# A change to a kernel

A Trainium2 kernel in Tile. Each change is traced through the code before it is run; then its result is given, and at the end why.

## The inputs

From the reference program:

~~~python
D_MODEL = 2048
BATCH = 1
SEQ = 128
DEPTH = 1
DEC_BATCH = 1
DEC_SEQ = 512
PAST_LEN = 128
GRID_W = 64
D_MIX = D_MODEL
D_CONV = D_MIX // 2
D_RNN = D_MIX - D_CONV
D_IN = 2 * D_CONV + 2 * D_RNN
CONV_W = 31
LRU_CONV_W = 4
LRU_BLOCKS = 16
LRU_BLK = D_RNN // LRU_BLOCKS
LRU_C = 8.0
N_KEYS = 128
N_EXPERTS = N_KEYS * N_KEYS
PEER_HEADS = 8
PEER_TOPK = 16
D_KEY = 128
TOKEN_BLOCK = 128
ALPHA = (2.0 * DEPTH) ** 0.25
BETA = (8.0 * DEPTH) ** -0.25
kernel_name = "hymba_conformer_rglru_peer_step"
_first_inputs = setup_inputs
_narrow_inputs = setup_inputs
~~~

The reference program's inputs, by name, type and shape:

~~~text
x_prompt: float32 [1, 128, 2048]
x_sample: float32 [1, 512, 2048]
state_rglru: float32 [1, 1, 2, 1024]
c: float32 [1, 2048]
c_ctx: float32 [2048]
w_ada: float32 [1, 2048, 12288]
b_ada: float32 [1, 12288]
w_in: float32 [1, 2048, 4096]
conv_w: float32 [1, 31, 1024]
conv_b: float32 [1, 1024]
conv_ln_g: float32 [1, 1024]
conv_ln_b: float32 [1, 1024]
lru_conv_w: float32 [1, 4, 1024]
lru_conv_b: float32 [1, 1024]
lru_wa: float32 [1, 2, 16, 64, 64]
lru_ba: float32 [1, 2, 1024]
lru_wx: float32 [1, 2, 16, 64, 64]
lru_bx: float32 [1, 2, 1024]
lru_lam: float32 [1, 2, 1024]
w_out: float32 [1, 2048, 2048]
ln1_g: float32 [1, 2048]
ln1_b: float32 [1, 2048]
w_query: float32 [1, 2048, 2048]
sub_keys: float32 [1, 8, 2, 128, 128]
peer_u: float32 [1, 16384, 2048]
peer_v: float32 [1, 16384, 2048]
ln2_g: float32 [1, 2048]
ln2_b: float32 [1, 2048]
~~~

## The kernel

This version passes the check below. Parts that the changes do not touch are left out, as marked.

~~~python
from contextlib import ExitStack
import concourse.bass as bass
import concourse.tile as tile
from concourse import mybir
from concourse._compat import with_exitstack
F32 = mybir.dt.float32
F32R = mybir.dt.float32r
U32 = mybir.dt.uint32
AF = mybir.ActivationFunctionType
ALU = mybir.AluOpType
AX = mybir.AxisListType
D = 2048
KT = 16
NB_TOK = 256
NA_TOK = 384
NG2 = 64
ND = 512 - NG2
NT = 5
GAP = 143
W = 655
ALPHA = 2.0 ** 0.25
EPS = 1e-6
PSUM = bass.MemoryType.PSUM
DRAM = bass.MemoryType.DRAM
P_CONVW, P_CONVB, P_CLG, P_CLB, P_LCW, P_LCB, P_BA, P_BX, P_LAM, P_H0 = 0, 31, 32, 33, 34, 38, 39, 41, 43, 45
NPAR = 47
@with_exitstack
def layer_kernel(ctx: ExitStack, tc: tile.TileContext, i: dict, y_p: bass.AP, y_s: bass.AP, st_o: bass.AP):
    nc = tc.nc
    V, S, G, T, Q = nc.vector, nc.scalar, nc.gpsimd, nc.tensor, nc.sync
    def pool(stack, name, bufs=1, **kw):
        return stack.enter_context(tc.tile_pool(name=name, bufs=bufs, **kw))
    dram = pool(ctx, "dram", space=DRAM)
    x1_d = dram.tile([NT * 128, D], F32, name="x1_d")
    u2_d = [dram.tile([128, D], F32, name=f"u2_d{t}") for t in range(2)]
    NBLK_T = ND // 32
    g_d = [dram.tile([128, 128, 32], F32, name=f"g_d{b}") for b in range(NBLK_T)]
    mod_d = {s: dram.tile([2, D], F32, name=f"mod_d{s}") for s in (2, 3, 4, 5)}
    const = pool(ctx, "const")
    ident = const.tile([128, 128], F32, name="ident")
    iota = const.tile([128, 128], F32, name="iota")
    Q.dma_start(ident, i["consts"][:, 0:128])
    Q.dma_start(iota, i["consts"][:, 128:256])
    par = const.tile([128, 8, NPAR], F32, name="par")
    Q.dma_start(par, i["par"])
    neghalf = const.tile([128, 1], F32, name="neghalf")
    V.memset(neghalf, -0.5)
    ones = const.tile([128, 128], F32, name="ones")
    V.memset(ones, 1.0 / 1024.0)
    sp4 = const.tile([128, 8, 2], F32, name="sp4")
    sp8n = const.tile([128, 8, 2], F32, name="sp8n")
    hla = pool(ctx, "hla", 2)
    w_p = pool(ctx, "w", 2)
    def split(raw, eng=None):
        n = raw.shape[1:]
        hi = w_p.tile([128, *n], F32R, name="whi", tag="whi")
        lo = w_p.tile([128, *n], F32R, name="wlo", tag="wlo")
        S.copy(hi, raw)
        (eng or V).tensor_tensor(lo, raw, hi.bitcast(F32), op=ALU.subtract)
        return hi, lo
    more = []
    def load_w(src):
        p = w_p
        if more:
            more.append(more.pop(0))
            p = more[0]
        raw = p.tile([128, *src.shape[1:]], F32, name="wraw", tag="wraw", bufs=3)
        Q.dma_start(raw, src)
        return raw
    marks = []
    def mm3(out, ah, al, bh, bl, first, last):
        T.matmul(out, ah, bh, start=first, stop=False)
        T.matmul(out, ah, bl, start=False, stop=False)
        return T.matmul(out, al, bh, start=False, stop=last)
    def ln_stats(p, x):
        n = x.shape[0]
        st = p.tile([128, 4, 6], F32, name="bst", tag="bst", bufs=2)[0:n]
        for q in range(4):
            V.bn_stats(st[:, q, :], x[:, q * 512:(q + 1) * 512])
        mv = p.tile([128, 2], F32, name="bmv", tag="bmv", bufs=2)[0:n]
        V.bn_aggr(mv, st)
        r = p.tile([128, 1], F32, name="rstd", tag="rstd", bufs=3)[0:n]
        V.tensor_scalar(r, mv[:, 1:2], EPS, None, op0=ALU.add)
        G.tensor_tensor(r, r, neghalf[0:n], op=ALU.pow)
        return mv[:, 0:1], r
    es_ps = ExitStack()
    ps_ada = pool(es_ps, "ps_ada", 1, space=PSUM)
    ps_mm = pool(es_ps, "ps_mm", 5, space=PSUM)
    ps_tp = pool(es_ps, "ps_tp", 2, space=PSUM)
    es_hlb = ExitStack()
    hlb = pool(es_hlb, "hlb", 2)
    es_y = ExitStack()
    ybig = pool(es_y, "ybig", 1)
    def tp_bank():
        return ps_tp.tile([128, 512], F32, name="tp", tag="tp")
    def mm_bank():
        return ps_mm.tile([128, 512], F32, name="mm", tag="mm")
    ccs = const.tile([128, KT, 2], F32, name="ccs")
    sT = const.tile([128, KT, 32], F32, name="sT")
    Q.dma_start(ccs, i["cc"])
    V.memset(sT, 0.0)
    sgc = const.tile([128, KT, 2], F32, name="sgc")
    S.activation(sgc, ccs, AF.Sigmoid)
    V.tensor_tensor(sT[:, :, 0:2], sgc, ccs, op=ALU.mult)
    modT = {s: const.tile([128, KT, 2], F32, name=f"modT{s}") for s in (0, 1)}
    def ada_finish(bank, s):
        ba = const.tile([128, 512], F32, name="ba", tag="ba", bufs=1)
        Q.dma_start(ba, i["b_ada"][:, s, :])
        mrow = const.tile([128, 512], F32, name="mrow", tag="mrow", bufs=1)
        V.tensor_tensor(mrow, bank, ba, op=ALU.add)
        if s in (1, 4):
            V.tensor_scalar(mrow, mrow, 1.0, None, op0=ALU.add)
        if s in (0, 1):
            tp = tp_bank()
            for b in range(4):
                T.transpose(tp[:, b * 128:(b + 1) * 128], mrow[:, b * 128:(b + 1) * 128], ident)
            V.tensor_copy(
                modT[s].rearrange("p (j b) g -> p b j g", b=4),
                tp.rearrange("p (b j r) -> p b j r", b=4, j=4)[:, :, :, 0:2],
            )
        else:
            for j in range(4):
                Q.dma_start(mod_d[s][:, j * 512:(j + 1) * 512], mrow[32 * j:32 * j + 2, :])
    w_ada = i["w_ada"]
    def ada_gen(s, p):
        bank = ps_ada.tile([128, 512], F32, name="adab", tag="adab")
        for kt in range(KT):
            was = []
            for h in range(2):
                wa = p.tile([128, 1024], F32, name="wa", tag="wa")
                Q.dma_start(wa, w_ada[kt * 128:(kt + 1) * 128, s * 2048 + h * 1024:s * 2048 + (h + 1) * 1024])
                was.append(wa)
            for j in range(4):
                T.matmul(
                    bank[32 * j:32 * j + 32, :],
                    sT[:, kt, :],
                    was[j // 2][:, (j % 2) * 512:(j % 2 + 1) * 512],
                    start=(kt == 0),
                    stop=(kt == KT - 1),
                    tile_position=(0, 32 * j),
                )
            yield
        ada_finish(bank, s)
        yield
    uhi_b = hlb.tile([128, KT, NB_TOK], F32R, name="uhi_b", tag="hlb")
    ulo_b = hlb.tile([128, KT, NB_TOK], F32R, name="ulo_b", tag="hlb")
    uhi_a = hla.tile([128, KT, ND], F32R, name="uhi_a", tag="hla")
    ulo_a = hla.tile([128, KT, ND], F32R, name="ulo_a", tag="hla")
    with ExitStack() as es:
        adp = pool(es, "ada0", 4)
        xp = pool(es, "xp", 2)
        xnT = ybig.tile([128, KT, 640], F32, name="xnT", tag="ybig")
        for t in range(NT):
            x = xp.tile([128, D], F32, name="x", tag="x")
            if t == 0:
                Q.dma_start(x, i["x_prompt"][0])
            else:
                Q.dma_start(x, i["x_sample"][0, (t - 1) * 128:t * 128])
                for n, c0 in (("er", 0), ("ec", 1024)):
                    e = xp.tile([128, 1024], F32, name="pos", tag="pos", bufs=1)
                    for h in range(2):
                        Q.dma_start(e[h * 64:(h + 1) * 64], i["ec"] if n == "ec" else i["er"][2 * (t - 1) + h:2 * (t - 1) + h + 1].broadcast_to([64, 1024]))
                    V.tensor_tensor(x[:, c0:c0 + 1024], x[:, c0:c0 + 1024], e, op=ALU.add)
            mu, rs = ln_stats(xp, x)
            xn = x
            V.tensor_scalar(xn, x, mu, rs, op0=ALU.subtract, op1=ALU.mult)
            for q in range(4):
                tp = tp_bank()
                for b in range(4):
                    k = 4 * q + b
                    T.transpose(tp[:, b * 128:(b + 1) * 128], xn[:, k * 128:(k + 1) * 128], ident)
                S.copy(xnT[:, 4 * q:4 * q + 4, t * 128:(t + 1) * 128], tp.rearrange("p (b n) -> p b n", b=4))
        for s in (1, 0):
            for _ in ada_gen(s, adp):
                pass
        sc, sh = modT[1], modT[0]
        for k in range(KT):
            V.tensor_scalar(xnT[:, k, 0:128], xnT[:, k, 0:128], sc[:, k, 0:1], sh[:, k, 0:1], op0=ALU.mult, op1=ALU.add)
            V.tensor_scalar(xnT[:, k, 128:640], xnT[:, k, 128:640], sc[:, k, 1:2], sh[:, k, 1:2], op0=ALU.mult, op1=ALU.add)
            S.copy(uhi_b[:, k, :], xnT[:, k, 0:256])
            S.copy(uhi_a[:, k, 0:NA_TOK], xnT[:, k, 256:640])
            V.tensor_tensor(ulo_b[:, k, :], xnT[:, k, 0:256], uhi_b[:, k, :].bitcast(F32), op=ALU.subtract)
            V.tensor_tensor(ulo_a[:, k, 0:NA_TOK], xnT[:, k, 256:640], uhi_a[:, k, 0:NA_TOK].bitcast(F32), op=ALU.subtract)
    def proj(src, mt, hl):
        hi_b, lo_b, hi_a, lo_a = hl
# ... lines 186 to 201 left out
    def gapped(ap, off):
        b = ap[:, off:off + 2 * GAP].rearrange("p (a n) -> p a n", n=GAP)[:, :, 0:128]
        a = ap[:, off + GAP + 128:off + GAP + 512]
        return b, a
    def two(ap):
        return ap.rearrange("p (a n) -> p a n", n=128)
    with ExitStack() as es:
        ada_p = pool(es, "ada1", 2)
        tmp = pool(es, "tmp", 11)
        wgp = pool(es, "wgp", 1)
        ybuf = ybig.tile([128, KT, W], F32, name="ybuf", tag="ybig")
        ns = const.tile([128, 16], F32, name="ns")
        def tt(name):
            return tmp.tile([128, 688], F32, name=name, tag="tmp")
        adas = [g for s in (2, 4, 3, 5) for g in [ada_gen(s, ada_p)]]
        def ada_step(n):
            for _ in range(n):
                while adas:
                    try:
                        next(adas[0])
                        break
                    except StopIteration:
                        adas.pop(0)
        lam = par[:, :, P_LAM:P_LAM + 2]
        sm = [const.tile([128, 8, 2], F32, name=f"sm{n}") for n in range(4)]
        V.tensor_scalar(sm[0], lam, -1.0, None, op0=ALU.mult)
        V.tensor_tensor(sm[1], lam, sm[0], op=ALU.min)
        S.activation(sm[1], sm[1], AF.Exp)
        V.tensor_scalar(sm[2], sm[1], 2.0, None, op0=ALU.add)
        V.reciprocal(sm[2], sm[2])
        V.tensor_tensor(sm[1], sm[1], sm[2], op=ALU.mult)
        V.tensor_tensor(sm[2], sm[1], sm[1], op=ALU.mult)
        V.memset(sm[3], 1.0 / 19.0)
        for n in range(8, -1, -1):
            V.tensor_tensor(sm[3], sm[3], sm[2], op=ALU.mult)
            V.tensor_scalar(sm[3], sm[3], 1.0 / (2 * n + 1), None, op0=ALU.add)
        V.tensor_tensor(sm[3], sm[3], sm[1], op=ALU.mult)
        V.tensor_scalar(sm[0], sm[0], 0.0, 4.0, op0=ALU.max, op1=ALU.mult)
        V.scalar_tensor_tensor(sp4, sm[3], 8.0, sm[0], op0=ALU.mult, op1=ALU.add)
        V.tensor_scalar(sp8n, sp4, -2.0, None, op0=ALU.mult)
        u1 = (uhi_b, ulo_b, uhi_a, ulo_a)
        for c in range(8):
# ... lines 244 to 248 left out
            pb, pa = proj(i["w_in"], c, u1)
            ada_step(3 if c < 4 else 2)
            z = tt("z")
            zb, za = gapped(z, 15)
# ... lines 253 to 257 left out
            co = ybuf[:, c, :]
            V.tensor_scalar(co, z[:, 0:W], par[:, c, 0:1], par[:, c, P_CONVB:P_CONVB + 1], op0=ALU.mult, op1=ALU.add)
            for k in range(1, 31):
                V.scalar_tensor_tensor(co, z[:, k:k + W], par[:, c, k:k + 1], co, op0=ALU.mult, op1=ALU.add)
            if c == 1:
                csum = tt("csum")[:, 0:W]
# ... lines 264 to 267 left out
        def ch_mean(src):
            banks = [tp_bank(), tp_bank()]
            for b, (o, n) in zip(banks, halves):
                T.matmul(b[:, 0:n], ones, src[:, o:o + n], start=True, stop=True)
            return banks
        def conv_norm():
            banks = ch_mean(csum)
            for c in range(8):
                for b, (o, n) in zip(banks, halves):
# ... lines 277 to 318 left out
        def rnn(c):
            xr = xrs.pop(c)
            wg = wgp.tile([128, 4, 128], F32, name="wg", tag="wg")
# ... lines 322 to 332 left out
            for d in range(2):
                th = tt("th")[:, 0:W]
                S.activation(th, gates[2 * d], AF.Tanh, scale=sp4[:, c, d:d + 1])
                ths.append(th)
            for d in range(2):
                S.activation(gates[2 * d], gates[2 * d], AF.Exp, scale=sp8n[:, c, d:d + 1])
            sqs_ = []
            for d in range(2):
                sq = tt("sq")[:, 0:W]
                S.activation(sq, ths[d], AF.Sqrt)
                sqs_.append(sq)
            hs = []
            for d in range(2):
                e0, ix, th, sq = gates[2 * d], gates[2 * d + 1], ths[d], sqs_[d]
                V.tensor_scalar(e0, e0, 0.5, 0.5, op0=ALU.mult, op1=ALU.add)
                V.scalar_tensor_tensor(th, th, 1.0, e0, op0=ALU.add, op1=ALU.mult)
                V.scalar_tensor_tensor(th, th, -2.0, e0, op0=ALU.add, op1=ALU.mult)
                G.tensor_tensor(ix, ix, xr, op=ALU.mult)
                V.tensor_tensor(sq, sq, th, op=ALU.mult)
                V.tensor_scalar(th, th, -2.0, -1.0, op0=ALU.mult, op1=ALU.add)
                V.scalar_tensor_tensor(ix, sq, -2.0, ix, op0=ALU.mult, op1=ALU.mult)
                h0 = par[:, c, P_H0 + d:P_H0 + d + 1]
                if d == 0:
                    V.tensor_tensor_scan(sq[:, 0:128], th[:, 0:128], ix[:, 0:128], 0.0, ALU.mult, ALU.add)
                    V.tensor_tensor_scan(sq[:, GAP:W], th[:, GAP:W], ix[:, GAP:W], h0, ALU.mult, ALU.add)
                    V.tensor_copy(ns[:, c:c + 1], sq[:, 127:128])
                else:
                    V.tensor_tensor_scan(sq[:, 127::-1], th[:, 127::-1], ix[:, 127::-1], 0.0, ALU.mult, ALU.add)
                    V.tensor_tensor_scan(sq[:, W - 1:GAP - 1:-1], th[:, W - 1:GAP - 1:-1], ix[:, W - 1:GAP - 1:-1], h0, ALU.mult, ALU.add)
                    V.tensor_copy(ns[:, 8 + c:9 + c], sq[:, 0:1])
                hs.append(sq)
            for o, n in ((0, 128), (GAP, 512)):
                (V if c == 7 else G).tensor_tensor(hs[0][:, o:o + n], hs[0][:, o:o + n], hs[1][:, o:o + n], op=ALU.add)
            pb, pa = proj(i["w_in"], 16 + c, u1)
            ada_step(2)
# ... lines 368 to 372 left out
            for o, n in ((0, 128), (GAP, 512)):
                V.tensor_tensor(yr[:, o:o + n], hs[0][:, o:o + n], tg[:, o:o + n], op=ALU.mult)
        rnn_in(0)
        for c in range(8):
            if c < 7:
                rnn_in(c + 1)
            rnn(c)
            if c == 0:
                conv_norm()
        ada_step(1000)
        tp = tp_bank()
        T.transpose(tp[0:16, 0:128], ns, ident)
        nso = const.tile([16, 128], F32, name="nso")
        V.tensor_copy(nso, tp[0:16, 0:128])
        Q.dma_start(st_o.rearrange("a b d (c p) -> (a b d c) p", p=128), nso)
        yhi_b = hlb.tile([128, KT, NB_TOK], F32R, name="yhi_b", tag="hlb")
        ylo_b = hlb.tile([128, KT, NB_TOK], F32R, name="ylo_b", tag="hlb")
        yhi_a = hla.tile([128, KT, ND], F32R, name="yhi_a", tag="hla")
        ylo_a = hla.tile([128, KT, ND], F32R, name="ylo_a", tag="hla")
        for k in range(KT):
            yb, ya = (ybuf[:, k, 0:2 * GAP].rearrange("p (a n) -> p a n", n=GAP)[:, :, 0:128], ybuf[:, k, GAP + 128:W])
            S.copy(two(yhi_b[:, k, :]), yb)
            S.copy(yhi_a[:, k, 0:NA_TOK], ya)
            V.tensor_tensor(two(ylo_b[:, k, :]), yb, two(yhi_b[:, k, :].bitcast(F32)), op=ALU.subtract)
            V.tensor_tensor(ylo_a[:, k, 0:NA_TOK], ya, yhi_a[:, k, 0:NA_TOK].bitcast(F32), op=ALU.subtract)
    es_y.close()
    rout = pool(ctx, "rout", 1, side="right")
    ids = rout.tile([128, 2, 128], U32, name="ids")
    gts = rout.tile([128, NT, 128], F32, name="gts")
    ij = rout.tile([128, NT - 1, 2, 128], F32, name="ij")
    es_r = ExitStack()
    rp = pool(es_r, "rp", 1, side="right")
    es_c = ExitStack()
    cp = pool(es_c, "cp", 1, side="right")
    es_cb = ExitStack()
    cpb = pool(es_cb, "cpb", 1, side="right")
    x1 = [(cpb if t < 2 else cp).tile([128, D], F32, name=f"x1_{t}") for t in range(NT)]
    def load_x(t):
        if t == 0:
            Q.dma_start(x1[0], i["x_prompt"][0])
            return
        Q.dma_start(x1[t], i["x_sample"][0, (t - 1) * 128:t * 128])
        for n, c0 in (("er", 0), ("ec", 1024)):
            e = cp.tile([128, 1024], F32, name="bc", tag="bc", bufs=2)
            for h in range(2):
                hs = slice(h * 64, (h + 1) * 64)
                Q.dma_start(e[hs], i["ec"] if n == "ec" else i["er"][2 * (t - 1) + h:2 * (t - 1) + h + 1].broadcast_to([64, 1024]))
            G.tensor_tensor(x1[t][:, c0:c0 + 1024], x1[t][:, c0:c0 + 1024], e, op=ALU.add)
    rr = [0]
    def alt(pattern):
        rr[0] += 1
        return pattern[rr[0] % len(pattern)]
    def w_out(yh, yl, ts, pattern, ngs, rate=0.0):
        for ng in ngs:
            cs = slice(ng * 512, (ng + 1) * 512)
            g1b = {}
            for g in sorted({min(t, 1) for t in ts}):
                g1b[g] = cp.tile([128, 512], F32, name="g1b", tag="g1b", bufs=2)
                Q.dma_start(g1b[g], mod_d[2][g:g + 1, cs].broadcast_to([128, 512]))
            banks = [mm_bank() for _ in ts]
            for kq in range(8):
                raw = load_w(i["w_out"][kq * 256:(kq + 1) * 256, cs].rearrange("(k p) n -> p k n", p=128))
                wh, wl = split(raw, alt(pattern))
                for kk in range(2):
                    k = 2 * kq + kk
                    for n in range(len(ts)):
                        sl = slice(n * 128, (n + 1) * 128)
                        mk = mm3(banks[n], yh[:, k, sl], yl[:, k, sl], wh[:, kk, :], wl[:, kk, :], k == 0, k == KT - 1)
                if rate:
                    marks.append(mk)
                    pace(rate)
            for n, t in enumerate(ts):
                if ng == 0:
                    load_x(t)
                tm = cp.tile([128, 512], F32, name="tm", tag="tm", bufs=1)
                V.tensor_tensor(tm, banks[n], g1b[min(t, 1)], op=ALU.mult)
                V.scalar_tensor_tensor(x1[t][:, cs], x1[t][:, cs], ALPHA, tm, op0=ALU.mult, op1=ALU.add)
    def norm(p, x):
        mu, rs = ln_stats(p, x)
        nm = p.tile([128, 1], F32, name="nm", tag="nm", bufs=2)
        V.tensor_scalar(nm, mu, rs, -1.0, op0=ALU.mult, op1=ALU.mult)
        S.activation(x, x, AF.Identity, scale=rs, bias=nm)
    def affine(x, g, b):
        for h in range(2):
            cs = slice(h * 1024, (h + 1) * 1024)
            gt_ = cp.tile([128, 1024], F32, name="bc", tag="bc", bufs=2)
            Q.dma_start(gt_, g[:, cs].broadcast_to([128, 1024]))
            bt_ = cp.tile([128, 1024], F32, name="bc", tag="bc", bufs=2)
            Q.dma_start(bt_, b[:, cs].broadcast_to([128, 1024]))
            V.tensor_tensor(x[:, cs], x[:, cs], gt_, op=ALU.mult)
            (G if h else V).tensor_tensor(x[:, cs], x[:, cs], bt_, op=ALU.add)
# ... lines 464 to 483 left out
    def top16(vals, idx, src, n):
        V.max(vals[:, 0:8], src)
        V.max_index(idx[:, 0:8], vals[:, 0:8], src)
        s2 = rp.tile([128, 128], F32, name="s2", tag="s2", bufs=1)
        V.match_replace(s2[:, 0:n], vals[:, 0:8], src, -3.0e38)
        V.max(vals[:, 8:16], s2[:, 0:n])
        V.max_index(idx[:, 8:16], vals[:, 8:16], s2[:, 0:n])
    def query(uh, ul, ts, pattern, heads, rate=0.0):
        nt = len(ts)
        N = nt * 128
        o = OFF if ts[0] else 0
        def rt(shape, name, dt=F32, bufs=2):
            return rp.tile([128, *shape], dt, name=name, tag=name, bufs=bufs)
# ... lines 497 to 572 left out
    TB, TA = (0, 1), (2, 3, 4)
    w_out(yhi_b, ylo_b, TB, (V,), range(4))
    u2hi_b = hlb.tile([128, KT, NB_TOK], F32R, name="u2hi_b", tag="hlb")
    u2lo_b = hlb.tile([128, KT, NB_TOK], F32R, name="u2lo_b", tag="hlb")
# ... lines 577 to 581 left out
    u2hi_a = hla.tile([128, KT, ND], F32R, name="u2hi_a", tag="hla")
    u2lo_a = hla.tile([128, KT, ND], F32R, name="u2lo_a", tag="hla")
    OFF = ND - NA_TOK
# ... lines 585 to 590 left out
    gp = pool(ctx, "gp", 1)
    def row_tile(name):
        return gp.tile([128, D], F32, name=name, tag="rows", bufs=2)
    def bcast(src, name, n=128):
        r = row_tile(name)
        Q.dma_start(r[0:n], src.broadcast_to([n, D]))
        return r[0:n]
    def finish(acc, g, out):
        n = acc.shape[0]
        mu, rs = ln_stats(gp, acc)
        V.tensor_scalar(acc, acc, mu, rs, op0=ALU.subtract, op1=ALU.mult)
        V.tensor_tensor(acc, acc, bcast(i["ln2_g"], "lg2", n), op=ALU.mult)
        V.tensor_tensor(acc, acc, bcast(i["ln2_b"], "lb2", n), op=ALU.add)
        Q.dma_start(out, acc)
    def resid(acc, peer, g, row0):
        n = acc.shape[0]
        V.tensor_tensor(acc, peer, bcast(mod_d[5][g:g + 1, :], "g2b", n), op=ALU.mult)
        x1t = row_tile("x1t")
        Q.dma_start(x1t[0:n], x1_d[row0:row0 + n, :])
        V.scalar_tensor_tensor(acc, x1t[0:n], ALPHA, acc, op0=ALU.mult, op1=ALU.add)
    NBLK = 16
    def gather_gen():
        def gather(src, idx):
            r = row_tile("rows")
            d = G.indirect_dma_start(out=r, out_offset=None, in_=src, in_offset=bass.IndirectOffsetOnAxis(ap=idx, axis=0))
            if len(marks) > LAG:
                tc.add_manual_dep(d.ins, marks[-1 - LAG].ins.name,
                                  mybir.DependencyInfo(mybir.DependencyClass.Sync, mybir.DependencyReason.DATA), reason="pace")
            return r
        ctxs = {}
        def setup(t):
            u = gp.tile([128, D], F32, name="urow", tag="urow", bufs=1)
            acc = gp.tile([128, D], F32, name="gacc", tag="gacc", bufs=1)
            coef = gp.tile([128, 128], F32, name="coef", tag="coef", bufs=2)
            dots = gp.tile([128, 128], F32, name="dots", tag="dots", bufs=2)
# ... lines 626 to 628 left out
            else:
                id2 = gp.tile([128, 64], U32, name="id2", bufs=1)
                gt2 = gp.tile([128, 64], F32, name="gt2", bufs=1)
# ... lines 632 to 636 left out
                idx, gt_ = id2, gt2
            return u, acc, coef, dots, idx, gt_
        def ustep(t, p):
            if t not in ctxs:
                ctxs[t] = setup(t)
            u, _, coef, dots, idx, gt_ = ctxs[t]
            r = gather(i["peer_u"], idx[:, p:p + 1])
            V.scalar_tensor_tensor(r, r, 1.0, u, op0=ALU.mult, op1=ALU.mult, accum_out=dots[:, p:p + 1])
            if p % NBLK == NBLK - 1:
                sl = slice(p + 1 - NBLK, p + 1)
                S.activation(coef[:, sl], dots[:, sl], AF.Gelu_apprx_tanh)
                V.tensor_tensor(coef[:, sl], coef[:, sl], gt_[:, sl], op=ALU.mult)
        def vstep(t, p):
            _, acc, coef, _, idx, _ = ctxs[t]
            r = gather(i["peer_v"], idx[:, p:p + 1])
            if p == 0:
                V.tensor_scalar(acc, r, coef[:, 0:1], None, op0=ALU.mult)
            else:
                V.scalar_tensor_tensor(acc, r, coef[:, p:p + 1], acc, op0=ALU.mult, op1=ALU.add)
            if t == 0 and p == 127:
                resid(acc, acc, 0, 0)
                finish(acc, 0, y_p[0])
            if t == 1 and p == 63:
                up = row_tile("up")
                Q.dma_start(up[0:NG2], acc[NG2:2 * NG2])
                acc = acc[0:NG2]
                V.tensor_tensor(acc, acc, up[0:NG2], op=ALU.add)
                resid(acc, acc, 1, 128)
                finish(acc, 1, y_s[0, 0:NG2])
        seq = [(0, p) for p in range(128)] + [(1, p) for p in range(64)]
        for n in range(len(seq) + NBLK):
            if n < len(seq):
                ustep(*seq[n])
                yield
            if n >= NBLK:
                vstep(*seq[n - NBLK])
                yield
    R_OUT, R_Q, R_A, R_V, R_SV = 0.8, 0.5, 0.8, 0.6, 0.75
    gg = gather_gen()
    LAG = 2
    due = [0.0]
    def pace(n):
        due[0] += n
        while due[0] >= 1.0:
            due[0] -= 1.0
            next(gg, None)
    query(u2hi_a, u2lo_a, TA, (G,), range(8), R_Q)
    es_r.close()
    es_ps.close()
    NS = 48
    ahead = []
    gep = pool(ctx, "gep", 2)
    ps_s = pool(ctx, "ps_s", 2, space=PSUM)
    def s_half(sps, e, half, rate):
        raw = load_w(i["peer_uT"][e, :, half * 8:half * 8 + 8, :])
        wh, wl = split(raw, G)
        for kk in range(8):
            k = half * 8 + kk
            T.matmul(sps, wh[:, kk, :], u2hi_a[:, k, :], start=(k == 0), stop=False)
            T.matmul(sps, wh[:, kk, :], u2lo_a[:, k, :], start=False, stop=False)
            mk = T.matmul(sps, wl[:, kk, :], u2hi_a[:, k, :], start=False, stop=(k == KT - 1))
        marks.append(mk)
        pace(rate)
    def s_stage(e, rate):
        sps = ps_s.tile([128, ND], F32, name="sps", tag="sps")
        for half in range(2):
            s_half(sps, e, half, rate)
            yield None
        ge = gep.tile([128, ND], F32, name="ge", tag="ge")
        S.activation(ge, sps, AF.Gelu_apprx_tanh)
        yield ge
    def ahead_gen():
        for e in range(NS):
            for ge in s_stage(e, R_A):
                if ge is None:
                    yield
            d_ = dram.tile([128, ND], F32, name=f"ge_d{e}")
            Q.dma_start(d_, ge)
            ahead.append(d_)
    ag = ahead_gen()
    with ExitStack() as es:
        sp_ = pool(es, "gst", 2)
        ps_t = pool(es, "ps_t", 1, space=PSUM)
        ps_g = pool(es, "ps_g", 4, space=PSUM)
        for blk in range(NBLK_T):
            td, n0 = divmod(blk * 32 + OFF, 128)
            if n0 == 0 or blk == 0:
                tp = ps_t.tile([128, 512], F32, name="tpg", tag="tpg")
                T.transpose(tp[:, 0:128], ij[:, td, 0, :], ident)
                T.transpose(tp[:, 128:256], ij[:, td, 1, :], ident)
                T.transpose(tp[:, 256:384], gts[:, td + 1, :], ident)
                ijgT = sp_.tile([128, 3, 128], F32, name="ijgT", tag="ijgT")
                S.copy(ijgT, tp[:, 0:384].rearrange("p (a n) -> p a n", a=3))
                nij = sp_.tile([128, 2, 128], F32, name="nij", tag="nij")
                V.tensor_scalar(nij[:, 0], ijgT[:, 0], -1.0, None, op0=ALU.mult)
                V.tensor_scalar(nij[:, 1], ijgT[:, 2], -1.0, None, op0=ALU.mult)
            st = sp_.tile([128, 128, 32], F32, name="gst", tag="gst")
            for t4 in range(8):
                bank = ps_g.tile([128, 4, 128], F32, name="gps", tag="gps")
                for tt_ in range(4):
                    n = n0 + t4 * 4 + tt_
                    A = sp_.tile([128, 128], F32, name="A", tag="A", bufs=6)
                    B = sp_.tile([128, 128], F32, name="B", tag="B", bufs=6)
                    if n % 3:
                        S.activation(A, iota, AF.Abs, bias=nij[:, 0, n:n + 1])
                        S.activation(A, A, AF.Relu, scale=nij[:, 1, n:n + 1], bias=ijgT[:, 2, n:n + 1])
                    else:
                        V.tensor_scalar(A, iota, ijgT[:, 0, n:n + 1], ijgT[:, 2, n:n + 1], op0=ALU.is_equal, op1=ALU.mult)
                    V.tensor_scalar(B, iota, ijgT[:, 1, n:n + 1], None, op0=ALU.is_equal)
                    T.matmul(bank[:, tt_, :], B, A, start=True, stop=True)
                S.copy(st[:, :, t4 * 4:t4 * 4 + 4], bank.rearrange("p t i -> p i t"))
                next(ag, None)
            Q.dma_start(g_d[blk], st)
        for _ in ag:
            pass
    with ExitStack() as es:
        dp = pool(es, "dp", 1)
        ps_v = pool(es, "ps_v", 4, space=PSUM)
        vaccT = dp.tile([128, KT, ND], F32, name="vaccT")
        CI = 8
        for q in range(128 // CI):
            wt = []
            for ii in range(CI):
                e = q * CI + ii
                if ii % 4 == 0:
                    gt = dp.tile([128, 4, NBLK_T, 32], F32, name="gt", tag="gt", bufs=1)
                    for b in range(NBLK_T):
                        Q.dma_start(gt[:, :, b, :], g_d[b][:, e:e + 4, :])
                if e < NS:
                    ge = gep.tile([128, ND], F32, name="ge", tag="ge")
                    Q.dma_start(ge, ahead[e])
                else:
                    ge = list(s_stage(e, R_SV))[-1]
                V.tensor_tensor(ge, ge, gt[:, ii % 4].rearrange("p b t -> p (b t)"), op=ALU.mult)
                eh = dp.tile([128, ND], F32R, name="eh", tag="eh", bufs=CI + 1)
                el = dp.tile([128, ND], F32R, name="el", tag="el", bufs=CI + 1)
                S.copy(eh, ge)
                V.tensor_tensor(el, ge, eh.bitcast(F32), op=ALU.subtract)
                wt.append((eh, el))
            for cb in range(8):
                cs = slice(cb * 256, (cb + 1) * 256)
                banks = [ps_v.tile([128, 512], F32, name="vps", tag="vps") for _ in range(2)]
                for i4 in range(CI // 4):
                    e = q * CI + 4 * i4
                    raw = load_w(i["peer_v"][e * 128:(e + 4) * 128, cs].rearrange("(i p) n -> p i n", p=128))
                    vh, vl = split(raw, G)
                    for x in range(4):
                        ii = 4 * i4 + x
                        eh, el = wt[ii]
                        for d2 in range(2):
                            ds_ = slice(d2 * 128, (d2 + 1) * 128)
                            mk = mm3(banks[d2][:, 0:ND], vh[:, x, ds_], vl[:, x, ds_], eh, el, ii == 0, ii == CI - 1)
                    marks.append(mk)
                    pace(R_V if e < NS else R_SV)
                for d2 in range(2):
                    if q == 0:
                        S.copy(vaccT[:, 2 * cb + d2, :], banks[d2][:, 0:ND])
                    else:
                        V.tensor_tensor(vaccT[:, 2 * cb + d2, :], vaccT[:, 2 * cb + d2, :], banks[d2][:, 0:ND], op=ALU.add)
        pace(10000)
        CW = 112
        for c in range(ND // CW):
            acc = gp.tile([128, D], F32, name="facc", tag=("gacc", "urow")[c % 2])[0:CW]
            for k4 in range(4):
                bank = ps_v.tile([128, 512], F32, name="vps", tag="vps")
                for b in range(4):
                    T.transpose(bank[0:CW, b * 128:(b + 1) * 128], vaccT[:, 4 * k4 + b, c * CW:(c + 1) * CW], ident)
                S.copy(acc[:, k4 * 512:(k4 + 1) * 512], bank[0:CW, :])
            resid(acc, acc, 1, 128 + NG2 + c * CW)
            finish(acc, 1, y_s[0, NG2 + c * CW:NG2 + (c + 1) * CW])
def _arrays(inp):
    import numpy as np
    a = {}
    f = lambda k: np.asarray(inp[k])
    a["x_prompt"], a["x_sample"] = f("x_prompt"), f("x_sample")
    a["cc"] = np.stack([f("c_ctx").reshape(KT, 128), f("c").reshape(KT, 128)], -1).transpose(1, 0, 2)
    a["w_ada"] = f("w_ada")[0]
    ba = f("b_ada").reshape(6, 4, 512)
    bp = np.zeros((4, 32, 6, 512), np.float32)
    for g in range(2):
        bp[:, g] = ba.transpose(1, 0, 2)
    a["b_ada"] = bp.reshape(128, 6, 512)
    a["w_in"] = f("w_in")[0].reshape(KT, 128, 32, 128).transpose(2, 1, 0, 3)
    a["w_out"] = f("w_out")[0]
    a["w_query"] = f("w_query")[0].reshape(KT, 128, 16, 128).transpose(2, 1, 0, 3)
    a["keysT"] = f("sub_keys")[0].reshape(16, 128, 128).transpose(2, 0, 1)
    rows = [f("conv_w")[0], f("conv_b"), f("conv_ln_g"), f("conv_ln_b"), f("lru_conv_w")[0], f("lru_conv_b"),
            f("lru_ba")[0], f("lru_bx")[0], f("lru_lam")[0], f("state_rglru").reshape(2, 1024)]
    a["par"] = np.concatenate(rows, 0).reshape(NPAR, 8, 128).transpose(2, 1, 0)
    wg = np.zeros((2, 64, 8, 2, 2, 2, 64), np.float32)
    for m, k in enumerate(("lru_wa", "lru_wx")):
        w = f(k)[0].reshape(2, 8, 2, 64, 64)
        for b in range(2):
            wg[b, :, :, :, m, b, :] = w[:, :, b].transpose(2, 1, 0, 3)
    a["wg"] = wg.reshape(128, 8, 4, 128)
    a["peer_u"], a["peer_v"] = f("peer_u")[0], f("peer_v")[0]
    a["peer_uT"] = a["peer_u"].reshape(128, 128, KT, 128).transpose(0, 3, 2, 1)
    for k in ("ln1_g", "ln1_b", "ln2_g", "ln2_b"):
        a[k] = f(k)
    om = (1.0 / (10000.0 ** (np.arange(512, dtype=np.float32) / np.float32(512)))).astype(np.float32)
    for k, n in (("er", 8), ("ec", 64)):
        p = np.arange(n, dtype=np.float32)[:, None] * om
        a[k] = np.concatenate([np.sin(p), np.cos(p)], -1).astype(np.float32)
    a["consts"] = np.concatenate([np.eye(128, dtype=np.float32), np.tile(np.arange(128, dtype=np.float32), (128, 1))], 1)
    return {k: np.ascontiguousarray(v) for k, v in a.items()}
_OUTS = {"y_prompt": (1, 128, 2048), "y_sample": (1, 512, 2048), "new_state": (1, 1, 2, 1024)}
def _program(arrays):
    import concourse.bacc as _bacc
    nc = _bacc.Bacc("TRN2", target_bir_lowering=False, num_devices=1)
    aps = {k: nc.dram_tensor("in_" + k, a.shape, mybir.dt.from_np(a.dtype), kind="ExternalInput").ap() for k, a in arrays.items()}
    outs = [nc.dram_tensor(k, s, F32, kind="ExternalOutput").ap() for k, s in _OUTS.items()]
    with tile.TileContext(nc) as tc:
        layer_kernel(tc, aps, *outs)
    return nc
def kernel(**inputs):
    from concourse.bass_utils import run_bass_kernel_spmd as _run
    arrays = _arrays(inputs)
    nc = _program(arrays)
    r = _run(nc, [{"in_" + k: a for k, a in arrays.items()}], core_ids=[0])
    return tuple(r.results[0][k] for k in _OUTS)
~~~

## The check

Each version is built for the chip and then run in the instruction-level simulator with its race detector on. The run must end, and the outputs must be finite and agree with the reference within bounds. A version can fail by a data race, a semaphore race, a deadlock, NaN or inf, wrong values, a read of memory that it has not written, or a refusal by the build. The simulator fills memory that was never written with NaN and refuses most reads of bytes that still belong to an earlier tile. Tile gives a tile its slot at its first write; tiles of one tag take their slots in the order in which the code first writes them, while other ready work may be reordered; a deadlock over slots is found when the kernel is built.

## Change 1, to the kernel above

~~~diff
--- before.py
+++ after.py
@@ -41,14 +41,16 @@
     iota = const.tile([128, 128], F32, name="iota")
     Q.dma_start(ident, i["consts"][:, 0:128])
     Q.dma_start(iota, i["consts"][:, 128:256])
-    par = const.tile([128, 8, NPAR], F32, name="par")
+    es_k = ExitStack()
+    kc = pool(es_k, "kc", side="right")
+    par = kc.tile([128, 8, NPAR], F32, name="par")
     Q.dma_start(par, i["par"])
     neghalf = const.tile([128, 1], F32, name="neghalf")
     V.memset(neghalf, -0.5)
-    ones = const.tile([128, 128], F32, name="ones")
+    ones = kc.tile([128, 128], F32, name="ones")
     V.memset(ones, 1.0 / 1024.0)
-    sp4 = const.tile([128, 8, 2], F32, name="sp4")
-    sp8n = const.tile([128, 8, 2], F32, name="sp8n")
+    sp4 = kc.tile([128, 8, 2], F32, name="sp4")
+    sp8n = kc.tile([128, 8, 2], F32, name="sp8n")
     hla = pool(ctx, "hla", 2)
     w_p = pool(ctx, "w", 2)
     def split(raw, eng=None):
@@ -95,18 +97,18 @@
         return ps_tp.tile([128, 512], F32, name="tp", tag="tp")
     def mm_bank():
         return ps_mm.tile([128, 512], F32, name="mm", tag="mm")
-    ccs = const.tile([128, KT, 2], F32, name="ccs")
-    sT = const.tile([128, KT, 32], F32, name="sT")
+    ccs = kc.tile([128, KT, 2], F32, name="ccs")
+    sT = kc.tile([128, KT, 32], F32, name="sT")
     Q.dma_start(ccs, i["cc"])
     V.memset(sT, 0.0)
-    sgc = const.tile([128, KT, 2], F32, name="sgc")
+    sgc = kc.tile([128, KT, 2], F32, name="sgc")
     S.activation(sgc, ccs, AF.Sigmoid)
     V.tensor_tensor(sT[:, :, 0:2], sgc, ccs, op=ALU.mult)
-    modT = {s: const.tile([128, KT, 2], F32, name=f"modT{s}") for s in (0, 1)}
+    modT = {s: kc.tile([128, KT, 2], F32, name=f"modT{s}") for s in (0, 1)}
     def ada_finish(bank, s):
-        ba = const.tile([128, 512], F32, name="ba", tag="ba", bufs=1)
+        ba = kc.tile([128, 512], F32, name="ba", tag="ba", bufs=1)
         Q.dma_start(ba, i["b_ada"][:, s, :])
-        mrow = const.tile([128, 512], F32, name="mrow", tag="mrow", bufs=1)
+        mrow = kc.tile([128, 512], F32, name="mrow", tag="mrow", bufs=1)
         V.tensor_tensor(mrow, bank, ba, op=ALU.add)
         if s in (1, 4):
             V.tensor_scalar(mrow, mrow, 1.0, None, op0=ALU.add)
@@ -210,7 +212,7 @@
         tmp = pool(es, "tmp", 11)
         wgp = pool(es, "wgp", 1)
         ybuf = ybig.tile([128, KT, W], F32, name="ybuf", tag="ybig")
-        ns = const.tile([128, 16], F32, name="ns")
+        ns = kc.tile([128, 16], F32, name="ns")
         def tt(name):
             return tmp.tile([128, 688], F32, name=name, tag="tmp")
         adas = [g for s in (2, 4, 3, 5) for g in [ada_gen(s, ada_p)]]
@@ -223,7 +225,7 @@
                     except StopIteration:
                         adas.pop(0)
         lam = par[:, :, P_LAM:P_LAM + 2]
-        sm = [const.tile([128, 8, 2], F32, name=f"sm{n}") for n in range(4)]
+        sm = [kc.tile([128, 8, 2], F32, name=f"sm{n}") for n in range(4)]
         V.tensor_scalar(sm[0], lam, -1.0, None, op0=ALU.mult)
         V.tensor_tensor(sm[1], lam, sm[0], op=ALU.min)
         S.activation(sm[1], sm[1], AF.Exp)
@@ -382,7 +384,7 @@
         ada_step(1000)
         tp = tp_bank()
         T.transpose(tp[0:16, 0:128], ns, ident)
-        nso = const.tile([16, 128], F32, name="nso")
+        nso = kc.tile([16, 128], F32, name="nso")
         V.tensor_copy(nso, tp[0:16, 0:128])
         Q.dma_start(st_o.rearrange("a b d (c p) -> (a b d c) p", p=128), nso)
         yhi_b = hlb.tile([128, KT, NB_TOK], F32R, name="yhi_b", tag="hlb")
@@ -396,6 +398,7 @@
             V.tensor_tensor(two(ylo_b[:, k, :]), yb, two(yhi_b[:, k, :].bitcast(F32)), op=ALU.subtract)
             V.tensor_tensor(ylo_a[:, k, 0:NA_TOK], ya, yhi_a[:, k, 0:NA_TOK].bitcast(F32), op=ALU.subtract)
     es_y.close()
+    es_k.close()
     rout = pool(ctx, "rout", 1, side="right")
     ids = rout.tile([128, 2, 128], U32, name="ids")
     gts = rout.tile([128, NT, 128], F32, name="gts")
@@ -683,7 +686,7 @@
     query(u2hi_a, u2lo_a, TA, (G,), range(8), R_Q)
     es_r.close()
     es_ps.close()
-    NS = 48
+    NS = 60
     ahead = []
     gep = pool(ctx, "gep", 2)
     ps_s = pool(ctx, "ps_s", 2, space=PSUM)
@@ -698,7 +701,7 @@
         marks.append(mk)
         pace(rate)
     def s_stage(e, rate):
-        sps = ps_s.tile([128, ND], F32, name="sps", tag="sps")
+        sps = ps_s.tile([128, 512], F32, name="sps", tag="sps")[:, 0:ND]
         for half in range(2):
             s_half(sps, e, half, rate)
             yield None
@@ -753,57 +756,111 @@
         dp = pool(es, "dp", 1)
         ps_v = pool(es, "ps_v", 4, space=PSUM)
         vaccT = dp.tile([128, KT, ND], F32, name="vaccT")
-        CI = 8
-        for q in range(128 // CI):
-            wt = []
-            for ii in range(CI):
-                e = q * CI + ii
-                if ii % 4 == 0:
-                    gt = dp.tile([128, 4, NBLK_T, 32], F32, name="gt", tag="gt", bufs=1)
-                    for b in range(NBLK_T):
-                        Q.dma_start(gt[:, :, b, :], g_d[b][:, e:e + 4, :])
-                if e < NS:
-                    ge = gep.tile([128, ND], F32, name="ge", tag="ge")
-                    Q.dma_start(ge, ahead[e])
-                else:
-                    ge = list(s_stage(e, R_SV))[-1]
-                V.tensor_tensor(ge, ge, gt[:, ii % 4].rearrange("p b t -> p (b t)"), op=ALU.mult)
-                eh = dp.tile([128, ND], F32R, name="eh", tag="eh", bufs=CI + 1)
-                el = dp.tile([128, ND], F32R, name="el", tag="el", bufs=CI + 1)
-                S.copy(eh, ge)
-                V.tensor_tensor(el, ge, eh.bitcast(F32), op=ALU.subtract)
-                wt.append((eh, el))
+        chunks = [(e, 4) for e in range(0, NS, 4)]
+        while chunks[-1][0] + chunks[-1][1] < 128:
+            e = chunks[-1][0] + chunks[-1][1]
+            chunks.append((e, 4 if (128 - e) % 8 else 8))
+        gts_ = {}
+        def gt_gen():
+            for g in range(32):
+                gts_[g] = dp.tile([128, 4, NBLK_T, 32], F32, name="gt", tag="gt", bufs=2)
+                for b in range(NBLK_T):
+                    Q.dma_start(gts_[g][:, :, b, :], g_d[b][:, 4 * g:4 * g + 4, :])
+                    yield g
+        gtg = gt_gen()
+        wts = {}
+        def prep(e):
+            if e < NS:
+                ge = gep.tile([128, ND], F32, name="ge", tag="ge")
+                Q.dma_start(ge, ahead[e])
+            else:
+                ge = list(s_stage(e, R_SV))[-1]
+            V.tensor_tensor(ge, ge, gts_[e // 4][:, e % 4].rearrange("p b t -> p (b t)"), op=ALU.mult)
+            eh = dp.tile([128, ND], F32R, name="eh", tag="eh", bufs=9)
+            el = dp.tile([128, ND], F32R, name="el", tag="el", bufs=9)
+            S.copy(eh, ge)
+            V.tensor_tensor(el, ge, eh.bitcast(F32), op=ALU.subtract)
+            wts[e] = (eh, el)
+        gpos = [0]
+        def gt_step(n, lim):
+            for _ in range(n):
+                if gpos[0] < lim * NBLK_T:
+                    gpos[0] += 1
+                    next(gtg)
+        gt_step(2 * NBLK_T, 2)
+        for q, (e0, ce) in enumerate(chunks):
+            for e in range(e0, e0 + ce):
+                if e not in wts:
+                    prep(e)
+            last = e0 + ce == 128
+            if last:
+                pace(10000)
+                CW, NC = 112, ND // 112
+                f0 = hla.tile([128, KT, ND], F32, name="f0", tag="hla").rearrange("p a b -> p (a b)")
+                f1 = hla.tile([128, KT, ND], F32, name="f1", tag="hla").rearrange("p a b -> p (a b)")
+                accs = (f0[0:CW, 0:3 * D].rearrange("p (c n) -> p c n", c=3), f1[0:CW, 0:D].rearrange("p (c n) -> p c n", c=1))
+                lg2, lb2 = f1[0:CW, D:2 * D], f1[0:CW, 2 * D:3 * D]
+                g2b = gp.tile([128, D], F32, name="g2b", tag="urow", bufs=1)[0:CW]
+                Q.dma_start(g2b, mod_d[5][1:2, :].broadcast_to([CW, D]))
+                Q.dma_start(lg2, i["ln2_g"].broadcast_to([CW, D]))
+                Q.dma_start(lb2, i["ln2_b"].broadcast_to([CW, D]))
+                bst = gp.tile([128, NC, 8, 6], F32, name="bstf")[0:CW]
             for cb in range(8):
                 cs = slice(cb * 256, (cb + 1) * 256)
                 banks = [ps_v.tile([128, 512], F32, name="vps", tag="vps") for _ in range(2)]
-                for i4 in range(CI // 4):
-                    e = q * CI + 4 * i4
+                if last and cb % 2 == 0:
+                    x1t = row_tile("x1t")[0:CW].rearrange("p (c n) -> p c n", c=NC)
+                    Q.dma_start(x1t, x1_d[128 + NG2:NT * 128, cb * 256:cb * 256 + 512].rearrange("(c p) n -> p c n", p=CW))
+                for i4 in range(ce // 4):
+                    e = e0 + 4 * i4
                     raw = load_w(i["peer_v"][e * 128:(e + 4) * 128, cs].rearrange("(i p) n -> p i n", p=128))
                     vh, vl = split(raw, G)
                     for x in range(4):
-                        ii = 4 * i4 + x
-                        eh, el = wt[ii]
+                        eh, el = wts[e + x]
+                        f, l = i4 + x == 0, e + x == e0 + ce - 1
                         for d2 in range(2):
                             ds_ = slice(d2 * 128, (d2 + 1) * 128)
-                            mk = mm3(banks[d2][:, 0:ND], vh[:, x, ds_], vl[:, x, ds_], eh, el, ii == 0, ii == CI - 1)
+                            mk = mm3(banks[d2][:, 0:ND], vh[:, x, ds_], vl[:, x, ds_], eh, el, f, l)
                     marks.append(mk)
                     pace(R_V if e < NS else R_SV)
+                    gt_step(2, min(32, (e0 + ce) // 4 + 2))
                 for d2 in range(2):
                     if q == 0:
                         S.copy(vaccT[:, 2 * cb + d2, :], banks[d2][:, 0:ND])
                     else:
                         V.tensor_tensor(vaccT[:, 2 * cb + d2, :], vaccT[:, 2 * cb + d2, :], banks[d2][:, 0:ND], op=ALU.add)
-        pace(10000)
-        CW = 112
-        for c in range(ND // CW):
-            acc = gp.tile([128, D], F32, name="facc", tag=("gacc", "urow")[c % 2])[0:CW]
-            for k4 in range(4):
-                bank = ps_v.tile([128, 512], F32, name="vps", tag="vps")
-                for b in range(4):
-                    T.transpose(bank[0:CW, b * 128:(b + 1) * 128], vaccT[:, 4 * k4 + b, c * CW:(c + 1) * CW], ident)
-                S.copy(acc[:, k4 * 512:(k4 + 1) * 512], bank[0:CW, :])
-            resid(acc, acc, 1, 128 + NG2 + c * CW)
-            finish(acc, 1, y_s[0, NG2 + c * CW:NG2 + (c + 1) * CW])
+                if not last:
+                    if cb % 2 and e0 + 4 + cb // 2 < NS:
+                        prep(e0 + 4 + cb // 2)
+                    continue
+                for d2 in range(2):
+                    dt = 2 * cb + d2
+                    bank = ps_s.tile([128, 512], F32, name="fps", tag="sps")
+                    for c in range(NC):
+                        T.transpose(bank[0:CW, c * 128:(c + 1) * 128], vaccT[:, dt, c * CW:(c + 1) * CW], ident)
+                    bv = bank[0:CW].rearrange("p (c n) -> p c n", c=NC)
+                    for a, c0, c1 in ((accs[0], 0, 3), (accs[1], 3, 4)):
+                        V.tensor_tensor(a[:, :, dt * 128:(dt + 1) * 128], bv[:, c0:c1],
+                                        g2b[:, dt * 128:(dt + 1) * 128].unsqueeze(1).to_broadcast([CW, c1 - c0, 128]), op=ALU.mult)
+                for a, c0, c1 in ((accs[0], 0, 3), (accs[1], 3, 4)):
+                    V.scalar_tensor_tensor(a[:, :, cs], x1t[:, c0:c1, (cb % 2) * 256:(cb % 2 + 1) * 256], ALPHA, a[:, :, cs], op0=ALU.mult, op1=ALU.add)
+                    for c in range(c0, c1):
+                        V.bn_stats(bst[:, c, cb, :], a[:, c - c0, cs])
+        for c in range(NC):
+            acc = accs[c // 3][:, c % 3, :]
+            mv = gp.tile([128, 2], F32, name="bmv", tag="bmv", bufs=2)[0:CW]
+            V.bn_aggr(mv, bst[:, c])
+            r = gp.tile([128, 1], F32, name="rstd", tag="rstd", bufs=3)[0:CW]
+            V.tensor_scalar(r, mv[:, 1:2], EPS, None, op0=ALU.add)
+            G.tensor_tensor(r, r, neghalf[0:CW], op=ALU.pow)
+            nm = gp.tile([128, 1], F32, name="nmf", bufs=2)[0:CW]
+            V.tensor_scalar(nm, mv[:, 0:1], r, -1.0, op0=ALU.mult, op1=ALU.mult)
+            for h in range(2):
+                hs = slice(h * 1024, (h + 1) * 1024)
+                S.activation(acc[:, hs], acc[:, hs], AF.Identity, scale=r, bias=nm)
+                V.tensor_tensor(acc[:, hs], acc[:, hs], lg2[:, hs], op=ALU.mult)
+                (G if h else V).tensor_tensor(acc[:, hs], acc[:, hs], lb2[:, hs], op=ALU.add)
+                Q.dma_start(y_s[0, NG2 + c * CW:NG2 + (c + 1) * CW, hs], acc[:, hs])
 def _arrays(inp):
     import numpy as np
     a = {}
~~~

### Trace

1. The hunks, in order.
- `kc`, a right-side pool on `es_k`, takes over `par`, `ones`, `sp4`, `sp8n`, then `ccs`, `sT`, `sgc`, `modT`, `ba`, `mrow`, `ns`, `sm*` and `nso` from `const`. `es_k.close()` follows `es_y.close()`.
- `NS` goes from 48 to 60, giving 12 more DRAM tiles `ge_d48` to `ge_d59`.
- `sps` becomes `[128, 512]` sliced to `ND` = 448.
- The value loop gets variable `chunks`, a `gt` generator (tag "gt", bufs 2), `prep(e)` with `eh`/`el` bufs 9, and prefetch.
- In the last chunk, `f0`, `f1` (tag "hla"), `g2b` (tag "urow"), `bstf` and `x1t` (tag "rows") feed a fused tail with `fps` (tag "sps"). A short normalisation loop writes `y_s`.

2. Is anything in `kc` used after `es_k.close()`? The printed readers of `par`, `sp4`, `sp8n` and `ones` are in the mixer and its helpers, before the close. `sT`, `ba` and `mrow` belong to `ada_gen`; `ada_step(1000)` drains four generators of 17 yields each before the `ns` transpose. `neghalf`, `ident` and `iota`, which later code uses, stay in `const`. conv_norm, norm_pair and query are partly left out; no printed line in them names a moved tile after the close.

3. Do the pool stacks nest? On the right, `kc` is the first pool opened in the printed code, and it closes before `rout`, `rp`, `cp` and `cpb` open there. On the left, nothing changes order. `rout` tiles may land on `kc` bytes whose last users are DMAs out of `mrow` and `nso`; Tile releases a tile only after all its accessors, DMAs included.

4. Space in the last phase. Growth: a second `gt` of 4·14·32·4 = 7168 B, `bstf` 4·8·6·4 = 768 B, `nmf` 2·32 = 64 B, in all 8000 B. Freed from `const`: 1504 + 512 + 128 + 128 + 2048 + 128 + 256 + 4096 + 64 + 256 + 512 = 9632 B. The net falls by 1632 B. In the mixer phase the same bytes only change sides. PSUM: `ps_s` 2 banks and `ps_v` 4 banks, 6 of 8; `sps` at 512·4 = 2048 B is exactly one bank, which the PSUM page of the Trainium skill gives as the limit for one matmul output.

5. `chunks`: 15 entries (0,4) to (56,4). Then e = 60: 68 % 8 = 4 gives (60,4); e = 64: 64 % 8 = 0 gives eights, 64, 72, ..., 120. The end is 128 exactly, so `last` is true once, for (120, 8). `ahead` must hold 60 entries: 14 blocks of 8 `next(ag)` give 112 of 120 yields, and `for _ in ag` completes the rest.

6. Is a `gt` group loaded before `prep` reads it, and is its slot free in time? `gt_step(28, 2)` loads groups 0 and 1.
- Chunk 0: `prep(0..3)` reads group 0 first. Then `lim` = 3, and two steps per `cb` load group 2 into group 0's slot. Prefetch at cb = 1, 3, 5, 7 reads group 1, already loaded.
- Chunk 13 (e0 = 52): loads group 15 into group 13's slot, whose readers ran in chunk 12, and prefetches 56 to 59 from group 14.
- Chunk 14: `lim` = 17 loads group 16; the test `60 < NS` is false, so no prefetch.
- Chunk 15 (60,4): `prep(60..63)` reads group 15, then group 17 replaces it.
- Chunk 16 (64,8): reads groups 16 and 17, then `lim` = 20 needs 28 steps of the 32 available.
- Chunk 112: `lim` = 32. The last chunk needs no loads; the 448 `next` calls match the 448 yields.
Every slot reuse waits only on readers earlier in the code, so no cycle arises there.

7. Do `eh`/`el` overflow 9 slots? At cb = 7 of a four-chunk, the entries e0 to e0+7 are live, eight. In chunk 16, eight new tiles follow matmuls of chunk 15 that all stand earlier, so a ninth or later claim waits only backwards. `ge` has 2 slots and its readers end inside the same `prep`.

8. Accumulation flags: `f` is true for i4 = x = 0, `l` for `e + x == e0 + ce - 1`. With ce = 4 that is x = 3; with ce = 8 it is i4 = 1, x = 3. One start per bank per `cb`, one stop; `vaccT` gets a copy at q = 0 and adds later. Both `banks` are separate PSUM tiles, so neither start clears the other's bits.

9. `f0`, `f1` on "hla". The slots belong to `u2hi_a` and `u2lo_a`, whose last readers are the S matmuls of `prep(127)`. All preps of the last chunk precede this block. The first write to the tag is `lg2` in `f1`, before `f0`. Could that order lock? Both earlier tiles become releasable without either new one, so whichever slot comes first serves. Sizes: 16·448 = 7168 floats; `f0` uses 3·2048 = 6144, `f1` uses three disjoint ranges of 2048.

10. `urow` and `rows`: `pace(10000)` exhausts `gg` first, so `u`'s readers and the gather rows come earlier; later `pace` calls hit `next(gg, None)`. `g2b` then takes "urow". `x1t` is written at cb = 0, 2, 4, 6 and read in that cb and the next, with 2 slots. Its source rows 192:640 are 448 = 4·112, and 4·512 floats fill one row tile. gather_gen and setup are partly left out; the printed order suffices here.

11. The fused tail. For cb = 0: dt 0 and 1 transpose `vaccT[:, dt, c*112:(c+1)*112]` into `[112, 128]` at columns c·128 of `fps`, filling 512 columns. The PSUM page says transposes packed into one bank are harmless because nothing accumulates. VectorE then reads one PSUM input and one SBUF input, `g2b` broadcast over c, all starting at partition 0; the page allows one PSUM tensor input. The ALPHA step reads `a[:, :, cs]`, 256 columns, both halves just written, and adds `ALPHA * x1`. At cb = 7 the columns are 1792:2048, and `x1t`'s second half supplies them.

12. `bst[:, c, cb, :]` is written for all 4 × 8 pairs before `bn_aggr(mv, bst[:, c])`; the eight pieces have equal counts of 256. `nm` = -mu·r, and Identity gives (x - mu)·r, as `out = func(scale * in + bias)` on the ScalarE page confirms. `lg2` and `lb2` were loaded for 112 partitions, the range read. The GpSimd ops here touch SBUF only. Output rows 64 + c·112 end at 512, each in two halves.

13. Could `fps` strand a live `sps`? The last `sps` is read by the Gelu of `prep(127)`, earlier in the code, so both slots free themselves.

14. Weighing: no step left a fault. The riskiest new access is `lg2` and `f0` overwriting the `u2` slots while S stages still exist; it is closed by `if e not in wts: prep(e)` running through 127 before `if last:`. Remaining doubt lies in left-out lines that might name a moved tile, and in builder acceptance of the broadcast view. The forecast is that the version passes.

Verdict before the run: it passes the check (chance of passing: 87 in 100).

### Result

The version passed the check.

## Why change 1 passed

A near version read memory that it had not written, or went out of bounds:

~~~text
RuntimeError: Attempt to read data for sbuf tensor gt_19237 (id: 3059) accessed memory that's potentially conflicting with
  - gt_18822 (line 766, id: 3001)
~~~

From that version to this one:

~~~diff
--- before.py
+++ after.py
@@ -824,5 +824,5 @@
                     marks.append(mk)
                     pace(R_V if e < NS else R_SV)
-                    gt_step(2, min(32, (e0 + ce) // 4 + (2 if e0 + ce >= NS else 1)))
+                    gt_step(2, min(32, (e0 + ce) // 4 + 2))
                 for d2 in range(2):
                     if q == 0:
~~~

The easiest place to break is the two-slot `gt` ring against the prefetch `prep(e0 + 4 + cb // 2)`, which reads the next chunk's group one chunk early. The line that keeps it right is `gt_step(2, min(32, (e0 + ce) // 4 + 2))`.

In the first chunk the limit is 3, so group 2 loads there. It needs 14 parts, and eight trips of `cb` at two steps give 16. Group 0, whose slot it takes, was read by `prep(0)` to `prep(3)` beforehand. The second chunk's `prep(8)` at `cb` = 1 therefore finds every part of group 2 written.

The near version added only 1 while `e0 + ce` was below `NS`. Its first chunk had limit 2, already reached by `gt_step(2 * NBLK_T, 2)`, so it loaded nothing. Its second chunk began group 2, and only 4 of 14 parts were issued when `prep(8)` multiplied by the whole `gts_[2][:, 0]`. The other parts still held the earlier tile. The message names two `gt` tiles; likely `gt_19237` is group 2 and `gt_18822` is group 0.

The rule comes from the check and the message: the simulator refuses most reads of bytes still belonging to an earlier tile, this one included. The code's issue order decides it. The chip was not run.

The trace in hindsight. The forecast was right, and step 6 decided it: "two steps per `cb` load group 2 into group 0's slot" while the prefetch "reads group 1, already loaded". It omitted one count for the four-row chunks, 14 parts against 16 steps, and step 14 named the "hla" reuse as riskiest although the near failure was in the `gt` ring. Steps 2 and 10 leaned on partly left-out lines, and the pass settles in the simulator their doubts and the builder doubt about the broadcast view in step 14.

To carry over. When a change prefetches consumers one chunk ahead of a tile loaded in many pieces over a loop, count the pieces issued before the first early read, using the load limit of the preceding chunk.
